# A change to a kernel

A Trainium2 kernel in Tile. Each change is traced through the code before it is run; then its result is given, and at the end why.

## The inputs

From the reference program:

~~~python
D_MODEL = 1024
BATCH = 1
SEQ = 256
DEPTH = 2
N_META = 16
BLOCK = 128
PAD = BLOCK - N_META
MLA_HEADS = 8
MLA_NOPE = 64
MLA_ROPE = 32
MLA_QK = MLA_NOPE + MLA_ROPE
MLA_V = 64
Q_LORA = 384
KV_LORA = 256
ROPE_BASE = 10000.0
FOX_HEADS = 8
FOX_DIM = 64
CONV_WIDTH = 3
D_FF = 4 * D_MODEL
EPS = 1e-6
NEG = -1e30
N_EVEN = (DEPTH + 1) // 2
N_ODD = DEPTH // 2
ATTN_SPLITS = (Q_LORA, KV_LORA, MLA_ROPE, FOX_HEADS * FOX_DIM, FOX_HEADS * FOX_DIM, FOX_HEADS * FOX_DIM, FOX_HEADS)
ATTN_IN = Q_LORA + KV_LORA + MLA_ROPE + 3 * FOX_HEADS * FOX_DIM + FOX_HEADS
MIX_OUT = MLA_HEADS * MLA_V + FOX_HEADS * FOX_DIM
N_MIXERS = 2
N_ATTN_LAYERS = (DEPTH + 1) // 2
N_MLSTM_LAYERS = DEPTH // 2
DA_HEADS = 8
DA_HEAD_DIM = 64
DA_V_DIM = 2 * DA_HEAD_DIM
DA_PROJ = 3 * DA_HEADS * 2 * DA_HEAD_DIM
Q_BLOCK = 128
REL_BUCKETS = 32
REL_MAX_DIST = 128
ML_HEADS = 4
ML_V_DIM = D_MODEL // ML_HEADS
ML_QK_DIM = ML_V_DIM // 2
ML_CHUNK = 64
CONV_WIDTH_2 = 4
D_FF_2 = 4 * D_MODEL
def setup_inputs(seed=0):
    out = dict(first_inputs(seed))
    for name, value in second_inputs(seed + 1).items():
        if name != "x":
            out[name + "_2"] = value
    return out
def setup_inputs(seed=0):
    import zlib
    import numpy as np
    out = dict(_drawn_inputs(seed))
    spreads = {}
    factors = {'g_mix': 3.331,
     'g_mlp': 3.057,
     'g_cq': 8.0,
     'g_ckv': 8.0,
     'g_q_mla': 8.0,
     'g_k_mla': 8.0,
     'g_q_fox': 8.0,
     'g_k_fox': 8.0,
     'b_forget': 64.0,
     'attn_lambda_q1_2': 200.0,
     'attn_lambda_k1_2': 3.395,
     'attn_lambda_q2_2': 23.208,
     'mlstm_norm_2': 13.216,
     'mlstm_b_i_2': 200.0,
     'mlstm_conv_b_2': 200.0,
     'mlstm_head_norm_2': 128.321,
     'rel_bias_2': 4.664,
     'attn_norm_2': 8.0,
     'attn_lambda_k2_2': 8.0,
     'attn_subln_2': 8.0,
     'mlp_norm_2': 8.0,
     'mlstm_conv_w_2': 4.613}
    for name, (base, spread) in spreads.items():
        noise = np.random.default_rng([zlib.crc32(name.encode()), seed]).standard_normal(out[name].shape)
        drawn = base * np.exp(spread * noise) if base else spread * noise
        out[name] = __import__('jax').numpy.asarray(drawn.astype(out[name].dtype))
    for name, factor in factors.items():
        out[name] = (out[name] * factor).astype(out[name].dtype)
    return out
~~~

## The kernel

This version passes the check below. Parts that the changes do not touch are left out, as marked.

~~~python
from contextlib import ExitStack
import concourse.bass as bass
import concourse.tile as tile
from concourse import mybir
F32 = mybir.dt.float32
F32R = mybir.dt.float32r
AF = mybir.ActivationFunctionType
ALU = mybir.AluOpType
AX = mybir.AxisListType
PSUM = bass.MemoryType.PSUM
DRAM = bass.MemoryType.DRAM
P = 128
D = 1024
NC8 = D // P
SEQ = 256
NMETA = 16
T = SEQ + NMETA
NM = 14
TM = T - NM
EPS = 1e-6
NEG = -1e30
LOW = -3.0e38
WBLK = 16
WG = 4
LAMBDA_INIT = 0.2
HOLD = 32
LAG = 4
HOLDN = 32
CUT_ATTN, CUT_DIFF = 4, 5
FOX_ORDER = (4, 5, 6, 7, 0, 1, 2, 3)
FOX_FIRST = 3
TOKCH = ((0, 16), (16, 128), (144, 128))
VEC_COLS = (
# ... lines 34 to 40 left out
VOFF = {}
# ... lines 42 to 45 left out
NVEC = _o
CST_COLS = (
# ... lines 48 to 50 left out
COFF = {}
# ... lines 52 to 55 left out
NCST = _o
BL = 384
X_HOME = 32
U_HOMES = (0, 8, 8, 0)
HOME = 8
BASE_TAGS = ("acc", "sq", "r_lg", "r_y", "r_t")
def queue_behind(tc, later, earlier):
    tc.add_manual_dep(
        later.ins, earlier.ins.name,
        mybir.DependencyInfo(mybir.DependencyClass.NoSync, mybir.DependencyReason.DATA),
        reason="issue order")
def starts_after(tc, later, earlier):
    tc.add_manual_dep(
        later.ins, earlier.ins.name,
        mybir.DependencyInfo(mybir.DependencyClass.Sync, mybir.DependencyReason.DATA),
        reason="both banks free")
class Weights:
    def __init__(self, tc, stream, rawp, wsp):
        self.tc, self.nc, self.stream, self.rawp, self.wsp = tc, tc.nc, stream, rawp, wsp
        self.held = (0, 0, None, None)
        self.pos = 0
        self.shared = False
        self.n = 0
    def _ensure(self):
        nc = self.nc
        if self.pos % WBLK == 0 and self.pos:
            self.raw = self.rawp.tile([P, WBLK * P], F32, name="raw")
            nc.sync.dma_start(self.raw, self.stream[self.pos // WBLK])
        if self.pos % WG == 0:
            o = (self.pos % WBLK) * P
            src = self.raw[:, o:o + WG * P]
            self.hi = self.wsp.tile([P, WG * P], F32R, name="whi")
            self.lo = self.wsp.tile([P, WG * P], F32R, name="wlo")
# ... lines 89 to 97 left out
    def hold(self, act, dve, skip):
        self.held = (self.pos + skip, self.pos + skip + HOLDN, act, dve)
    def first(self, i):
        if i == 0:
            self.raw = self.rawp.tile([P, WBLK * P], F32, name="raw")
        cs = slice(i * WG * P, (i + 1) * WG * P)
        self.nc.sync.dma_start(self.raw[:, cs], self.stream[0][:, cs])
    def one(self):
        self._ensure()
        o = (self.pos % WG) * P
        self.pos += 1
        return self.hi[:, o:o + P], self.lo[:, o:o + P]
    def wide(self):
        assert self.pos % WG == 0
        self._ensure()
        self.pos += WG
        return self.hi, self.lo
class Model:
    def __init__(self, ctx, tc, ins, out, tap=None):
        self.tc, self.nc, self.ins, self.out = tc, tc.nc, ins, out
        nc = self.nc
        self.v, self.s, self.g, self.te = nc.vector, nc.scalar, nc.gpsimd, nc.tensor
        self.tap = tap or (lambda name, ap: None)
        self.cp = ctx.enter_context(tc.tile_pool(name="cp", bufs=1))
        self.bp = ctx.enter_context(tc.tile_pool(name="bp", bufs=2))
        rawp = ctx.enter_context(tc.tile_pool(name="rawp", bufs=3))
        wsp = ctx.enter_context(tc.tile_pool(name="wsp", bufs=6))
        self.pd = ctx.enter_context(tc.tile_pool(name="pd", bufs=3, space=PSUM))
        self.ps = ctx.enter_context(tc.tile_pool(name="ps", bufs=2, space=PSUM))
        self.px = ctx.enter_context(tc.tile_pool(name="px", bufs=2, space=PSUM))
        self.py = ctx.enter_context(tc.tile_pool(name="py", bufs=1, space=PSUM))
        self.W = Weights(tc, ins["wstream"], rawp, wsp)
    def vec(self, name, i=0, p0=0, p1=P):
        o = VOFF[name] + i
        return self.vecs[p0:p1, o:o + 1]
    def cst(self, name, p0=0, p1=P):
        o = COFF[name]
        w = dict(CST_COLS)[name]
        return self.consts[p0:p1, o:o + w]
    def sel(self, rows, h):
        return self.cst("ident", 0, rows)[:, h:h + 1].to_broadcast([rows, P])
    def dtile(self, n, rows=P):
        t = self.pd.tile([P, 512], F32, name="d")
        return t[0:rows, 0:n]
    def xtile(self, n, rows=P):
        t = self.px.tile([P, 512], F32, name="x")
        return t[0:rows, 0:n]
    def stile(self):
        return self.ps.tile([P, 512], F32, name="s")
    def ytile(self, n, rows=P):
        t = self.py.tile([P, 512], F32, name="y")
        return t[0:rows, 0:n]
    def tmp(self, tag, n, rows=P, bufs=None, dt=F32, width=None):
        pool = self.bp if tag in BASE_TAGS else self.tp
        t = pool.tile([P, width or n], dt, tag=tag, name=tag, **({"bufs": bufs} if bufs else {}))
        return t[0:rows, 0:n]
    def mm3(self, pt, w, ah, al, first, last):
        wh, wl = w
        te = self.te
        te.matmul(pt, wh, ah, start=first, stop=False)
        te.matmul(pt, wh, al, start=False, stop=False)
        te.matmul(pt, wl, ah, start=False, stop=last)
    def bank(self, kinds, i, n):
        k = kinds[i] if i < len(kinds) else 'd'
        return {'d': self.dtile, 'x': self.xtile, 'y': self.ytile, 's': lambda n: self.stile()[:, 0:n]}[k](n)
    def group(self, ah, al, n, pt=None):
        if pt is None:
            pt = self.dtile(n)
        K = len(ah)
        for k in range(K):
            self.mm3(pt, self.W.one(), ah[k], al[k], k == 0, k == K - 1)
        return pt
    def split(self, out_h, out_l, src, scale=None):
        if scale is None:
            self.s.activation(out=out_h, in_=src, func=AF.Copy)
            self.v.tensor_tensor(out=out_l, in0=src, in1=out_h.bitcast(F32), op=ALU.subtract)
        else:
            self.s.activation(out=out_h, in_=src, func=AF.Copy, scale=scale)
            self.v.scalar_tensor_tensor(
                out=out_l, in0=src, scalar=scale, in1=out_h.bitcast(F32), op0=ALU.mult, op1=ALU.subtract)
    def rsqrt(self, out, src, scale=1.0, eps=(None, 0.0), mul=1.0, k=-40):
        rows, n = src.shape[0], src.shape[-1]
        lg = self.tmp("r_lg", n, rows, width=T)
        y = self.tmp("r_y", n, rows, width=T)
        t = self.tmp("r_t", n, rows, width=T)
        back = 2.0 ** (k // 2)
        kw = {} if eps[0] is None else {"bias": eps[0][0:rows]}
        self.s.activation(out=lg, in_=src, func=AF.Ln, scale=scale * 2.0 ** k, **kw)
        i1 = self.s.activation(out=y, in_=lg, func=AF.Exp, scale=-0.5)
        self.v.scalar_tensor_tensor(
            out=t, in0=y, scalar=-0.5 * mul * scale * 2.0 ** k * back, in1=y, op0=ALU.mult, op1=ALU.mult)
        self.v.scalar_tensor_tensor(out=t, in0=src, scalar=eps[1], in1=t, op0=ALU.add, op1=ALU.mult)
        i2 = self.v.scalar_tensor_tensor(out=out, in0=t, scalar=1.5 * mul * back, in1=y, op0=ALU.add, op1=ALU.mult)
        return i1, i2
    def eps_for(self, scale):
        return (self.eps, EPS / scale)
    def new_x(self, n, gain):
        self.xn = n
        self.acc = None
        o, pitch = (X_HOME, SEQ) if n == SEQ else (0, T)
        both = [self.xall[:, o + i * pitch:o + i * pitch + n] for i in range(2 * NC8)]
        self.xh, self.xl = both[:NC8], both[NC8:]
    def prep_first(self, c, h, gain, pst):
        n = self.xn
        self.split(self.xh[c], self.xl[c], h, self.vec(gain, c))
        sq = self.tmp("sq", n, width=T, bufs=4)
        if c % 3 == 1:
            self.s.activation(out=sq, in_=h, func=AF.Square)
        else:
            (self.g if c % 3 else self.v).tensor_tensor(out=sq, in0=h, in1=h, op=ALU.mult)
        self.te.matmul(pst, self.ones, sq, start=c == 0, stop=c == NC8 - 1)
# ... lines 209 to 225 left out
    def stats(self, pst=None):
        n = self.xn
        if pst is None:
            pst = self.xtile(n)
            self.v.tensor_tensor(out=self.acc, in0=self.sq7, in1=self.acc, op=ALU.add)
            self.te.matmul(pst, self.ones, self.acc, start=True, stop=True)
        rs = self.cp.tile([P, n], F32, tag="rs", name="rs", bufs=2, padded_shape=[P, T])
        i1, i2 = self.rsqrt(rs, pst, 1.0 / D, self.eps_for(1.0 / D))
        self.W.hold(i1, i2, HOLD)
        self.rs = rs
        return pst
    def tok_rs(self, chunks):
        rt = self.cp.tile([P, 4], F32, tag="rt", name="rt", bufs=2)
        row = self.dp.tile([1, T], F32, name="rs_row", bufs=2)
        end = chunks[-1][0] + chunks[-1][1]
        self.nc.sync.dma_start(row[:, 0:end], self.rs[0:1, 0:end])
        for i, (o, n) in enumerate(chunks):
            self.nc.sync.dma_start(rt[0:n, i:i + 1], row[0, o:o + n].unsqueeze(1))
        return rt
    def mlp(self, hv, n, after, home, extra=None):
        with self.tc.tile_pool(name="mlp", bufs=1) as mp, self.tc.tile_pool(name="mtp", bufs=2) as self.tp:
            self.mp = mp
            rs = self.rs
            K = 4 * NC8
            if home:
                mp.tile([P, home], F32, name="uhome")
            uh = [mp.tile([P, n], F32R, name=f"uh{m}") for m in range(K)]
            ul = [mp.tile([P, n], F32R, name=f"ul{m}") for m in range(K)]
# ... lines 254 to 266 left out
    def finish(self, ah, al, hv):
        te, v, s = self.te, self.v, self.s
        ident = self.cst("ident")
        K = len(ah)
        half = 4 * P
        fgain = self.mp.tile([P, D], F32, name="fgain")
        self.nc.sync.dma_start(fgain, self.ins["fgain"].partition_broadcast(P))
        ss = self.mp.tile([P, 2, 2], F32, name="ss")
        hg = [self.mp.tile([P, D], F32, name=f"hg{i}") for i in range(2)]
        sq = self.mp.tile([P, half], F32, name="hsq")
        part = self.mp.tile([P, 2, 2], F32, name="part")
        rt = self.mp.tile([P, 3, 2], F32, name="frt")
# ... lines 279 to 306 left out
            def passes(i, k):
                pt, ts = pts[i], slice(i * P, i * P + P)
                xh, xl = ah[k][:, ts], al[k][:, ts]
                wh, wl = ws[k]
                te.matmul(pt, xh, wh, start=k == 0, stop=False)
                te.matmul(pt, xh, wl, start=False, stop=False)
                te.matmul(pt, xl, wh, start=False, stop=k == K - 1)
                if k == 0:
                    for c in range(4):
                        te.matmul(pt[:, c * P:c * P + P], hv[4 * b + c][:, ts], ident, start=False, stop=False)
# ... lines 317 to 327 left out
    def project(self, ah, al, hv, n, after, cut=None, spare=False):
        for lo, hi in (((0, cut), (cut, len(ah))) if cut else ((0, len(ah)),)):
            last = hi == len(ah)
            for m in range(NC8):
                pt = self.stile()[:, 0:n] if spare and last and m in (3, 4) else None
                pt = self.group(ah[lo:hi], al[lo:hi], n, pt)
                self.v.tensor_tensor(out=hv[m], in0=pt, in1=hv[m], op=ALU.add)
                if last:
                    after(m)
    def norm_after(self, hv, n, gain, short=False):
        def after(m):
            if m == 0:
                self.new_x(n, gain)
            self.prep(m, hv[m], gain, short)
        return after
    def values(self, ah, al, chunks, evac):
        pts = [self.dtile(512, n) for _, n in chunks]
        K = len(ah)
        for k in range(K):
            wh, wl = self.W.wide()
            for (o, n), pt in zip(chunks, pts):
                xh, xl = ah[k][:, o:o + n], al[k][:, o:o + n]
                self.te.matmul(pt, xh, wh, start=k == 0, stop=False)
                self.te.matmul(pt, xh, wl, start=False, stop=False)
                self.te.matmul(pt, xl, wh, start=False, stop=k == K - 1)
        for i, pt in enumerate(pts):
            evac(i, pt)
    def attention(self, hv):
        with ExitStack() as c2:
            ap = c2.enter_context(self.tc.tile_pool(name="ap", bufs=1))
            self.tp = c2.enter_context(self.tc.tile_pool(name="atp", bufs=2))
# ... lines 359 to 362 left out
            v, s, g, te = self.v, self.s, self.g, self.te
            ident, ones = self.cst("ident"), self.ones
            oh = [ap.tile([P, TM], F32R, name=f"oh{c}") for c in range(8)]
            ol = [ap.tile([P, TM], F32R, name=f"ol{c}") for c in range(8)]
            def latent_proj(nch, cols, ahs, als, n):
                cs = []
                pts = [self.bank("dddss", c if cols == 0 else 2 + c, n) for c in range(nch)]
                K = len(ahs)
# ... lines 371 to 377 left out
                for pt in pts:
                    t = self.tmp("sq8", n, bufs=8, width=T)
                    v.tensor_tensor(out=t, in0=pt, in1=rs[:, cols:], op=ALU.mult)
                    cs.append(t)
                return cs
            def latent_norm(cs, gain, n):
                nch = len(cs)
                pst = self.xtile(n)
                for c in range(nch):
# ... lines 387 to 396 left out
                for c in range(nch):
                    t = cs[c]
                    v.scalar_tensor_tensor(out=t, in0=t, scalar=self.vec(gain, c), in1=b, op0=ALU.mult, op1=ALU.mult)
                    h_ = ap.tile([P, n], F32R, name=f"{gain}h{c}")
                    l_ = ap.tile([P, n], F32R, name=f"{gain}l{c}")
                    self.split(h_, l_, t)
                    oh_.append(h_)
                    ol_.append(l_)
                return oh_, ol_
            lat_kv = latent_proj(2, 0, xh, xl, T)
            lat_q = latent_proj(3, NM, xq, xql, TM)
            self.nc.sync.dma_start(self.consts, self.ins["consts"])
            kvh, kvl = latent_norm(lat_kv, "g_ckv", T)
            cqh, cql = latent_norm(lat_q, "g_cq", TM)
            pm = self.group(xh, xl, T)
            tabq = ap.tile([P, TM], F32, name="tabq")
            g.tensor_scalar(out=tabq, in0=self.cst("tab")[:, NM:], scalar1=self.vec("gq_mla"), scalar2=None, op0=ALU.mult)
            tabk = ap.tile([P, T], F32, name="tabk")
            g.tensor_scalar(out=tabk[64:], in0=self.cst("tab", 64), scalar1=self.vec("gk_rope", 0, 64), scalar2=None, op0=ALU.mult)
            kp = self.tmp("qsq", T)
            v.tensor_tensor(out=kp[64:], in0=pm[64:], in1=rs[64:], op=ALU.mult)
            fl = self.tmp("row", T, 8, bufs=4)
            v.tensor_tensor(out=fl, in0=pm[0:8], in1=rs[0:8], op=ALU.mult)
            sqpe = ap.tile([P, T], F32, name="sqpe")
            s.activation(out=sqpe[64:], in_=kp[64:], func=AF.Square)
            v.tensor_tensor(out=kp[64:], in0=kp[64:], in1=tabk[64:], op=ALU.mult)
            krp = self.xtile(T)
            te.matmul(krp, self.cst("dup", 64), kp[64:], start=True, stop=True)
            krot = tabk
            s.activation(out=krot[64:], in_=krp[64:], func=AF.Copy)
# ... lines 427 to 429 left out
            cumd = self.dp.tile([8, T], F32, name="cumd")
            self.nc.sync.dma_start(cumd, cum)
            sync = self.nc.sync
            fsq = [None] * 8
            fraw = [None] * 8
            kfd = self.dp.tile([16, T], F32, name="kfd")
            def fox_groups(js):
                for j in js:
                    n = T if j >= 4 else TM
                    pt = self.group(xh, xl, T) if j >= 4 else self.group(xq, xql, TM)
                    fraw[j] = ap.tile([P, n], F32, name=f"fqk{j}")
                    fsq[j] = self.tmp("sq8", n, bufs=8, width=T)
                    s.activation(out=fsq[j], in_=pt, func=AF.Square)
                    s.activation(out=fraw[j], in_=pt, func=AF.Copy, scale=self.vec("gk_fox") if j >= 4 else self.gqf8)
            def fox_norm():
                pf = self.xtile(T, 16)
                for i, j in enumerate(FOX_ORDER):
                    dst = pf if j >= 4 else pf[:, NM:]
                    te.matmul(dst, self.cst("self")[:, j * 16:j * 16 + 16], fsq[j], start=i == 0, stop=i == 7)
                fv16 = self.tmp("row", T, 16, bufs=4)
                v.scalar_tensor_tensor(out=fv16, in0=pf, scalar=1.0 / 64, in1=self.epsv, op0=ALU.mult, op1=ALU.add)
                kf = self.tmp("row", T, 16, bufs=4)
                self.rsqrt(kf, fv16)
                sync.dma_start(kfd, kf)
            fox_groups(FOX_ORDER[:FOX_FIRST])
            kss, ksq = [], []
            for j in range(4):
# ... lines 457 to 460 left out
                s.activation(out=q, in_=pt, func=AF.Square)
                kss.append(ks)
                ksq.append(q)
            psk = self.xtile(T, 8)
            for j in range(4):
                te.matmul(psk, self.cst("selk")[:, j * 8:j * 8 + 8], ksq[j], start=j == 0, stop=False)
            te.matmul(psk, self.cst("selpe", 64), sqpe[64:], start=False, stop=True)
            kap = self.tmp("row", T, 8, bufs=4)
            self.rsqrt(kap, psk, 1.0 / 96, self.eps_for(1.0 / 96))
            kapd = self.dp.tile([8, T], F32, name="kapd")
            sync.dma_start(kapd, kap)
            QT = []
            pq = self.ps.tile([P, 512], F32, name="s")
            qm = ap.tile([96, 2, 8], F32, name="qm")
            for h in range(8):
                pt = self.group(cqh, cql, TM)
                qt = ap.tile([P, TM], F32, name=f"qt{h}")
# ... lines 478 to 481 left out
                    te.matmul(pq[:, b * 8 + h:b * 8 + h + 1], q[0:96, 2 + b * P:2 + b * P + P], ones[0:96, 0:1], start=True, stop=True)
                g.tensor_copy(qm[:, :, h], q[0:96, 0:2])
                QT.append(qt)
            te.matmul(pq[0:2, 16:32], ones[0:96, 0:2], qm.rearrange("p t h -> p (t h)"), start=True, stop=True)
            rq = ap.tile([P, 16], F32, name="rq")
            rqm = ap.tile([2, 8], F32, name="rqm")
            self.rsqrt(rq, pq[:, 0:16], 1.0 / 96, self.eps_for(1.0 / 96), mul=-kv_scale)
            ssm = ap.tile([2, 8], F32, name="ssm")
            v.tensor_scalar(out=rqm, in0=pq[0:2, 24:32], scalar1=ident[0:2, 1:2], scalar2=None, op0=ALU.mult)
            v.scalar_tensor_tensor(out=ssm, in0=pq[0:2, 16:24], scalar=ident[0:2, 0:1], in1=rqm, op0=ALU.mult, op1=ALU.add)
            self.rsqrt(rqm, ssm, 1.0 / 96, self.eps_for(1.0 / 96), mul=kv_scale)
            KT = []
            for h in range(8):
                kt = ap.tile([P, T], F32, name=f"kt{h}")
                sync.dma_start(kt, kapd[h].partition_broadcast(P))
                r = 64 * (h % 2)
                v.tensor_tensor(out=kt[0:64], in0=kt[r:r + 64], in1=kss[h // 2][r:r + 64], op=ALU.mult)
                v.tensor_tensor(out=kt[64:], in0=kt[64:], in1=krot[64:], op=ALU.mult)
                KT.append(kt)
            def value_tiles(name):
                vd = ap.tile([P, 512], F32, name=f"{name}d")
                g.memset(vd, 0.0)
                return vd, ap.tile([P, 2, 512], F32, name=name)
            def token_values():
                vd, vt = value_tiles("vm")
                vdr = vd.rearrange("p (c e d) -> p c e d", e=2, d=64)
                def ev(i, pt):
                    if i:
                        s.activation(out=vt[:, i - 1], in_=pt, func=AF.Copy)
                        return
                    pr = pt.rearrange("p (c e d) -> p c e d", e=2, d=64)
                    for e in range(2):
                        s.activation(out=vdr[32 * e:32 * e + 16, :, e], in_=pr[:, :, e], func=AF.Copy)
                self.values(kvh, kvl, TOKCH, ev)
                return vd, vt
            def turned_values():
                vd, vt = value_tiles("vf")
                for c in range(4):
                    pt = self.group(xh, xl, T)
                    t = self.tmp("vft", T)
                    v.tensor_tensor(out=t, in0=pt, in1=rs, op=ALU.mult)
                    x = self.stile()
                    cs = slice(c * P, c * P + P)
                    for i in range(2):
                        te.transpose(x[:, i * P:i * P + P], t[:, 16 + i * P:16 + i * P + P], ident)
                    te.transpose(x[0:16, 2 * P:3 * P], t[:, 0:16], ident)
                    s.activation(out=vt[:, :, cs], in_=x[:, 0:2 * P].rearrange("p (i d) -> p i d", i=2), func=AF.Copy)
                    for e in range(2):
                        s.activation(out=vd[32 * e:32 * e + 16, c * P + 64 * e:c * P + 64 * e + 64],
                                     in_=x[0:16, 2 * P + 64 * e:2 * P + 64 * e + 64], func=AF.Copy)
                return vd, vt
            def minis(score, scale, banks, gate=None):
                sm_ = ap.tile([2, 4, 2, 32], F32, tag="mini_s", name="mini_s")
                g.memset(sm_, 0.0)
                sv = sm_[:, :, :, 0:16]
                bk = {'y': self.ytile, 'x': self.xtile, 'd': self.dtile, 's': lambda n, r: self.stile()[0:r, 0:n]}
                pms = [bk[b](64 * (3 - len(banks)), 2) for b in banks]
                pms = pms if len(pms) == 2 else [pms[0][:, 0:64], pms[0][:, 64:]]
                for e in range(2):
                    pm_ = pms[e].rearrange("p (h k) -> p h k", h=4)
                    for h in range(e, 8, 2):
                        score(pm_[:, h // 2, :], h)
                    if scale is not None:
                        sc_ = scale.rearrange("p (h e) -> p e h", e=2)[:, e].unsqueeze(2).to_broadcast([2, 4, 16])
                        v.tensor_tensor(out=sv[:, :, e], in0=pm_, in1=sc_, op=ALU.mult)
                    else:
                        v.tensor_tensor(out=sv[:, :, e], in0=pm_, in1=gate[:, :, e], op=ALU.subtract)
                mx = ap.tile([2, 4, 2], F32, tag="mini_m", name="mini_m")
                mxb = mx.unsqueeze(3).to_broadcast([2, 4, 2, 16])
                mk = self.cst("mmask", 0, 2).unsqueeze(1).unsqueeze(1).to_broadcast([2, 4, 2, 16])
                v.tensor_tensor(out=sv, in0=sv, in1=mk, op=ALU.add)
                v.tensor_reduce(out=mx, in_=sv, op=ALU.max, axis=AX.X)
                v.tensor_tensor(out=sv, in0=sv, in1=mxb, op=ALU.subtract)
                s.activation(out=sv, in_=sv, func=AF.Exp)
                v.tensor_reduce(out=mx, in_=sv, op=ALU.add, axis=AX.X)
                v.reciprocal(out=mx, in_=mx)
                v.tensor_tensor(out=sv, in0=sv, in1=mxb, op=ALU.mult)
                pt_ = self.ytile(8, 48)
                for j in range(4):
                    te.matmul(pt_[:, 2 * j:2 * j + 2], sm_[:, j].rearrange("p e k -> p (e k)")[:, 0:48], ident[0:2, 0:2], start=True, stop=True)
                res = ap.tile([48, 8], F32, name="mini_p", bufs=2)
                v.tensor_copy(res, pt_)
                return res
            mask = self.cst("maskb")
            p0s = [ap.tile([P, TM], F32, name=f"p0{i}") for i in range(2)]
            for p0 in p0s:
                g.memset(p0, 0.0)
            self.last_reduce = None
            def pair(j, score, scale, masks, vals, mini, oc):
                vd, vt = vals
                mn = self.tmp("mn", 4)
                sm_ = self.tmp("sm", 4)
                rc = self.tmp("rc", 4)
                pn = self.tmp("pn", 112)
                g.memset(pn, 0.0)
                pTs = []
                scs = [self.stile(), self.stile()]
                score(scs, j)
                for e in range(2):
                    h = 2 * j + e
                    sc = scs[e]
                    mk = masks(h)
                    pe_ = self.tmp("pexp", 416, bufs=3)
                    for i, (o, n) in enumerate(((0, 144), (144, 272))):
                        dst = pe_[:, o:o + n]
                        c = 2 * e + i
                        self.last_reduce = v.tensor_tensor_reduce(
                            out=dst, in0=sc[:, o:o + n], in1=mk[i], scale=scale(h, i), scalar=3.0e38,
                            op0=ALU.add, op1=ALU.min, accum_out=mn[:, c:c + 1])
                        s.activation(out=dst, in_=dst, func=AF.Exp, scale=-1.0, bias=mn[:, c:c + 1], accum_out=sm_[:, c:c + 1])
                    r2 = rc[:, 2 * e:2 * e + 2]
                    v.reciprocal(out=r2, in_=sm_[:, 2 * e:2 * e + 2])
                    for i, (o, n) in enumerate(((0, 144), (144, 272))):
                        r = r2[:, i:i + 1]
                        v.tensor_scalar(out=pe_[:, o + 16:o + n], in0=pe_[:, o + 16:o + n], scalar1=r, scalar2=None, op0=ALU.mult)
                        v.tensor_scalar(out=pn[:, i * 64 + e * 32:i * 64 + e * 32 + 16], in0=pe_[:, o:o + 16], scalar1=r, scalar2=None, op0=ALU.mult)
                    x = self.xtile(512)
                    te.transpose(x[:, 0:P], pe_[:, 16:144], ident)
                    te.transpose(x[:, P:2 * P], pe_[:, 160:288], ident)
                    te.transpose(x[:, 2 * P:384], pe_[:, 288:416], ident)
                    pT = self.tmp("pT", 384, bufs=3)
                    s.activation(out=pT, in_=x[:, 0:384], func=AF.Copy)
                    pTs.append(pT)
                p0 = p0s[j % 2]
                v.tensor_copy(p0[0:48, 0:2], mini[:, 2 * j:2 * j + 2])
                bank = self.bank("yxyxyxys", oc, 512)
                mt, po = bank[0:112, 384:512], bank[:, 0:TM]
                te.transpose(mt, pn, ident)
                for i in range(2):
                    s.activation(out=p0[0:48, 2 + i * P:2 + i * P + P], in_=mt[64 * i:64 * i + 48], func=AF.Copy)
                te.matmul(po, vd[:, j * P:j * P + P], p0, start=True, stop=False)
                for i, (o, ks) in enumerate(((2, slice(0, 256)), (130, slice(256, 384)))):
                    for e in range(2):
                        cs = slice((2 * j + e) * 64, (2 * j + e) * 64 + 64)
                        te.matmul(po[64 * e:64 * e + 64, o:], vt[:, i, cs], pTs[e][:, ks], start=False, stop=i == 1)
                self.split(oh[oc], ol[oc], po)
            def score_mla_mini(dst, h):
                te.matmul(dst, QT[h][:, 0:2], KT[h][:, 0:16], start=True, stop=True)
            def score_mla(scs, j):
                for e in range(2):
                    h = 2 * j + e
                    te.matmul(scs[e][:, 0:144], QT[h][:, 2:130], KT[h][:, 0:144], start=True, stop=True)
                    te.matmul(scs[e][:, 144:416], QT[h][:, 130:], KT[h], start=True, stop=True)
            def fox_mm(dst, h, q0, q1, n):
                r = 64 * (h % 2)
                return te.matmul(dst, fraw[h // 2][r:r + 64, q0 - NM:q1 - NM], fraw[4 + h // 2][r:r + 64, 0:n], start=True, stop=True)
            def score_fox_mini(dst, h):
                fox_mm(dst, h, 14, 16, 16)
            def score_fox(scs, j):
                before = None
                for o, n, q0 in ((0, 144, 16), (144, T, 144)):
                    for e in range(2):
                        mm = fox_mm(scs[e][:, o:o + n], 2 * j + e, q0, q0 + P, n)
                        if before is not None:
                            queue_behind(self.tc, mm, before)
                        elif self.last_reduce is not None:
                            starts_after(self.tc, mm, self.last_reduce)
                        before = mm
            def gate_mask(h):
                mk = self.tmp("fmk", 416, bufs=3)
                fb = mk[:, 144:]
                sync.dma_start(fb, cumd[h].partition_broadcast(P))
                g.tensor_tensor(out=mk[:, 0:144], in0=mask[:, T - 144:], in1=fb[:, 0:144], op=ALU.subtract)
                g.tensor_tensor(out=fb, in0=mask, in1=fb, op=ALU.subtract)
                return mk[:, 0:144], fb
            gate2 = ap.tile([2, 4, 2, 16], F32, name="gate2")
            sync.dma_start(gate2, cumd.rearrange("(h e) t -> h e t", e=2)[:, :, 0:16].partition_broadcast(2))
            def fox_scale():
                for j in (4, 0, 5, 1, 6, 2, 7, 3):
                    n = T if j >= 4 else TM
                    bc = self.tmp("fbc", n, bufs=3, width=T)
                    for e in range(2):
                        sync.dma_start(bc[64 * e:64 * e + 64], kfd[2 * j + e, T - n:].partition_broadcast(64))
                    g.tensor_tensor(out=fraw[j], in0=bc, in1=fraw[j], op=ALU.mult)
            vm = token_values()
# ... lines 657 to 659 left out
            for j in range(4):
                pair(j, score_mla, lambda h, i: rq[:, i * 8 + h:i * 8 + h + 1], lambda h: (mask[:, T - 144:], mask), vm, mini_m, j)
            fox_scale()
            mini_f = minis(score_fox_mini, None, "ys", gate2)
            vf = turned_values()
            for j in range(4):
                pair(j, score_fox, lambda h, i: -1.0, gate_mask, vf, mini_f, 4 + j)
            for c in range(8):
                self.tap(f"o{c}", oh[c].bitcast(F32))
            self.W.shared = True
            self.project(oh, ol, hv, TM, self.norm_after(hv, TM, "g_mlp0", True), CUT_ATTN, True)
            self.W.shared = False
    def log_sigmoid_setup(self, x, bias, rows, n):
        a = self.tmp("ls_a", n, rows, width=T, bufs=1)
        v, s = self.v, self.s
        p0 = x.shape[0]
        assert p0 == rows
        v.tensor_scalar(out=x, in0=x, scalar1=bias, scalar2=None, op0=ALU.add)
        s.activation(out=a, in_=x, func=AF.Abs)
        s.activation(out=a, in_=a, func=AF.Exp, scale=-1.0)
        last = s.activation(out=a, in_=a, func=AF.Ln, bias=self.one[0:rows])
        v.scalar_tensor_tensor(out=x, in0=x, scalar=0.0, in1=a, op0=ALU.min, op1=ALU.subtract)
        return last
    def conv(self, hv, hn):
        v, s, g = self.v, self.s, self.g
        with self.tc.tile_pool(name="cvp", bufs=1) as ap, self.tc.tile_pool(name="ctp", bufs=2) as self.tp:
            rs = self.rs
            rs2 = ap.tile([P, TM], F32, name="rs2")
# ... lines 688 to 691 left out
            for c in range(NC8):
# ... lines 693 to 707 left out
                h_ = ap.tile([P, SEQ], F32R, name=f"cvh{c}")
                l_ = ap.tile([P, SEQ], F32R, name=f"cvl{c}")
                self.split(h_, l_, o)
                oh.append(h_)
                ol.append(l_)
            self.project(oh, ol, hn, SEQ, self.norm_after(hn, SEQ, "g_mlp1", True))
    def bias_setup(self):
        v, g, te, nc, ins = self.v, self.g, self.te, self.nc, self.ins
        self.one_p = self.mp
        onehot = self.one_p.tile([32, BL], F32, name="onehot")
        nc.gpsimd.dma_start(onehot, ins["onehot"])
        negrow = self.one_p.tile([8, BL], F32, name="negrow")
        nc.gpsimd.dma_start(negrow, ins["negrow"])
        relb = self.one_p.tile([32, 8], F32, name="relb")
        nc.gpsimd.dma_start(relb, ins["relb"])
        pb = self.xtile(BL, 8)
        te.matmul(pb, relb, onehot, start=True, stop=True)
        br = self.one_p.tile([8, BL], F32, name="br")
        v.scalar_tensor_tensor(out=br, in0=pb, scalar=8.0, in1=negrow, op0=ALU.mult, op1=ALU.add)
        self.brd = self.dp.tile([8, BL], F32, name="brd")
        nc.sync.dma_start(self.brd, br)
        pl = self.xtile(2)
        pr = self.tmp("lamp", 2, 64)
# ... lines 731 to 735 left out
        lam = self.tmp("lam_", 4)
        v.tensor_tensor(out=lam[:, 0:1], in0=le[:, 0:1], in1=le[:, 1:2], op=ALU.subtract)
        v.tensor_scalar(out=lam[:, 0:1], in0=lam[:, 0:1], scalar1=LAMBDA_INIT, scalar2=None, op0=ALU.add)
        v.tensor_scalar(out=lam[:, 1:2], in0=lam[:, 0:1], scalar1=-1.0, scalar2=None, op0=ALU.mult)
        v.tensor_tensor(out=lam[:, 2:3], in0=lam[:, 0:1], in1=lam[:, 1:2], op=ALU.max)
        v.tensor_scalar(out=lam[:, 2:3], in0=lam[:, 2:3], scalar1=1.0, scalar2=None, op0=ALU.max)
        self.cw = self.cp.tile([P, 2], F32, name="cw")
        v.reciprocal(out=self.cw[:, 0:1], in_=lam[:, 2:3])
        v.tensor_tensor(out=self.cw[:, 1:2], in0=lam[:, 1:2], in1=self.cw[:, 0:1], op=ALU.mult)
        self.oeps = self.cp.tile([P, 1], F32, name="oeps")
        self.oeps1 = self.cp.tile([P, 1], F32, name="oeps1")
# ... lines 747 to 750 left out
    def diff(self, hv):
        v, s, g, te, nc = self.v, self.s, self.g, self.te, self.nc
        with self.tc.tile_pool(name="dap", bufs=1) as ap, self.tc.tile_pool(name="dap2", bufs=3) as ap2, self.tc.tile_pool(name="dtp", bufs=2) as self.tp:
# ... lines 754 to 757 left out
            for h in range(8):
                b = ap.tile([P, SEQ], F32, name=f"bt{h}")
                row = self.brd[h, 0:SEQ]
                nc.sync.dma_start(b, bass.AP(tensor=row.tensor, offset=row.offset, ap=[[1, P], [1, SEQ]]))
                bt.append(b)
            sub8 = ap.tile([P, 1], F32, name="sub8")
            v.tensor_scalar(out=sub8, in0=self.vec("subln"), scalar1=1.0 - LAMBDA_INIT, scalar2=None, op0=ALU.mult)
            ident = self.cst("ident")
            oh = [ap.tile([P, SEQ], F32R, name=f"doh{c}") for c in range(8)]
            ol = [ap.tile([P, SEQ], F32R, name=f"dol{c}") for c in range(8)]
            vt = [[None, None], [None, None]]
            def maps(h):
                half = h // 4
                if h % 4 == 0:
                    def ev(i, pt):
                        vt[half][i] = ap.tile([P, 512], F32, name=f"dv{half}{i}")
                        s.activation(out=vt[half][i], in_=pt, func=AF.Copy, scale=rt[:, i:i + 1])
                    self.values(self.xh, self.xl, chunks, ev)
                qk = []
                for nm in ("dq", "dk"):
                    pt = self.group(self.xh, self.xl, SEQ, self.bank("dy", 2 * h + (nm == "dk"), SEQ))
                    t = ap2.tile([P, SEQ], F32, name=nm)
                    v.tensor_tensor(out=t, in0=pt, in1=rs, op=ALU.mult)
                    qk.append(t)
                q, k = qk
                fl = bt[h][:, 0:SEQ]
# ... lines 784 to 790 left out
                sm_ = self.tmp("dsm", 4)
                pe_ = self.tmp("dpe", 768)
                for m in range(2):
                    for i, (src, o, n, mk) in enumerate((
                            (sm2[m][:, 0:P], m * P, P, b8[:, P:]),
                            (sm2[m][:, P:P + SEQ], 256 + m * SEQ, SEQ, b8))):
                        dst = pe_[:, o:o + n]
                        c = m * 2 + i
                        v.tensor_tensor_reduce(
                            out=dst, in0=src, in1=mk, scale=-0.125, scalar=3.0e38,
                            op0=ALU.add, op1=ALU.min, accum_out=mn[:, c:c + 1])
                        s.activation(out=dst, in_=dst, func=AF.Exp, scale=-1.0, bias=mn[:, c:c + 1], accum_out=sm_[:, c:c + 1])
# ... lines 803 to 808 left out
                for i, (o0, o1, o, n) in enumerate(((0, P, 0, P), (SEQ, 2 * SEQ, P, SEQ))):
                    (g, v)[i].tensor_scalar(out=pe_[:, o1:o1 + n], in0=pe_[:, o1:o1 + n], scalar1=rc[:, 2 + i:3 + i], scalar2=None, op0=ALU.mult)
                    v.scalar_tensor_tensor(out=at[:, o:o + n], in0=pe_[:, o0:o0 + n], scalar=rc[:, i:i + 1],
                                           in1=pe_[:, o1:o1 + n], op0=ALU.mult, op1=ALU.add)
# ... lines 813 to 841 left out
    def mlstm(self, hv):
        v, s, g, te, nc = self.v, self.s, self.g, self.te, self.nc
        with self.tc.tile_pool(name="map", bufs=1) as ap, self.tc.tile_pool(name="mltp", bufs=2) as self.tp:
# ... lines 845 to 848 left out
            ig = ap.tile([4, SEQ], F32, name="ig")
            v.tensor_tensor(out=ig, in0=pg[0:4], in1=rs[0:4], op=ALU.mult)
            v.tensor_scalar(out=ig, in0=ig, scalar1=self.vec("b_i", 0, 0, 4), scalar2=None, op0=ALU.add)
            lf = ap.tile([4, SEQ], F32, name="lf")
# ... lines 853 to 855 left out
            def sigmoid(out, in_):
                sig.append(s.activation(out=out, in_=in_, func=AF.Sigmoid))
                queue_behind(self.tc, sig[-1], ls)
            bb = ap.tile([4, SEQ], F32, name="bb")
# ... lines 860 to 862 left out
            mj = ap.tile([4, SEQ], F32, name="mj")
            v.tensor_tensor_scan(out=mj, data0=lf, data1=ig, initial=0.0, op0=ALU.add, op1=ALU.max)
            aa = ap.tile([4, SEQ + P], F32, name="aa")
            v.tensor_tensor(out=aa[:, 0:SEQ], in0=ig, in1=bb, op=ALU.subtract)
            v.tensor_scalar(out=aa[:, SEQ:], in0=aa[:, 0:P], scalar1=bb[:, P - 1:P], scalar2=None, op0=ALU.add)
            bm = ap.tile([4, SEQ], F32, name="bm")
            v.tensor_tensor(out=bm, in0=bb, in1=mj, op=ALU.subtract)
            em = ap.tile([4, SEQ], F32, name="em")
            self.s.activation(out=em, in_=mj, func=AF.Exp, scale=-1.0)
            rows = self.dp.tile([1, 8 * SEQ], F32, name="gate_rows")
# ... lines 873 to 875 left out
            bmb = ap.tile([P, 4, SEQ], F32, name="bmb")
            emb = ap.tile([P, 4, SEQ], F32, name="emb")
            nc.sync.dma_start(bmb, rows[0, 0:4 * SEQ].partition_broadcast(P).rearrange("p (h t) -> p h t", h=4))
            nc.sync.dma_start(emb, rows[0, 4 * SEQ:].partition_broadcast(P).rearrange("p (h t) -> p h t", h=4))
            bmc = ap.tile([P, 4, SEQ], F32, name="bmc")
# ... lines 881 to 883 left out
            at = ap.tile([P, 12], F32, name="at")
            def gate_columns():
                pa = self.xtile(12)
                for i in range(3):
                    te.matmul(pa[:, i * 4:i * 4 + 4], aa[:, i * P:i * P + P], ident[0:4, 0:4], start=True, stop=True)
                v.tensor_copy(at, pa)
            qk, og = [None] * 8, []
            for i in range(16):
# ... lines 892 to 898 left out
                if i % 2 == 0:
                    v.tensor_tensor(out=x[:, 0:SEQ], in0=pt, in1=rs, op=ALU.mult)
                    t = ap.tile([P, SEQ], F32, name=f"mlo{c}")
# ... lines 902 to 914 left out
                t = ap.tile([P, SEQ], F32, name=f"mlqk{c}")
# ... lines 916 to 921 left out
    def mlstm_heads(self, hv, ap, rt, qk, og, bmb, bmc, emb, at, ld):
        v, s, g, te, nc = self.v, self.s, self.g, self.te, self.nc
        chunks = ((0, P), (P, P))
        ident, causal = self.cst("ident"), self.cst("causal")
        vt = [[None, None], [None, None]]
        def vals(half):
            def ev(i, pt):
                vt[half][i] = ap.tile([P, 512], F32, name=f"mv{half}{i}")
                s.activation(out=vt[half][i], in_=pt, func=AF.Copy, scale=rt[:, i:i + 1])
            self.values(self.xh, self.xl, chunks, ev)
        oh = [ap.tile([P, SEQ], F32R, name=f"moh{c}") for c in range(8)]
        ol = [ap.tile([P, SEQ], F32R, name=f"mol{c}") for c in range(8)]
        qscale = float(P) ** -0.5
        def weigh(dst, sc, l0, l1):
            te.matmul(dst, l0, sc[:, 0:SEQ], start=True, stop=False)
            te.matmul(dst[:, P:], l1, sc[:, SEQ:], start=False, stop=True)
        def exp(**kw):
            queue_behind(self.tc, s.activation(**kw), ld)
        def scores(h):
# ... lines 941 to 947 left out
            sc = ap.tile([P, 384], F32, name=f"ml_sc{h}")
# ... lines 949 to 954 left out
            rd = ap.tile([P, SEQ], F32, name=f"ml_rd{h}")
# ... lines 956 to 984 left out
    def run(self):
        nc, tc, ins = self.nc, self.tc, self.ins
        v, s, g = self.v, self.s, self.g
        with ExitStack() as ctx:
            self.dp = ctx.enter_context(tc.tile_pool(name="dp", bufs=1, space=DRAM))
            self.nc.scalar.preload_act_table_set("natural_log_exp_and_others")
            cp = self.cp
            self.vecs = cp.tile([P, NVEC], F32, name="vecs")
            nc.sync.dma_start(self.vecs, ins["vecs"])
            ht = [cp.tile([P, T], F32, name=f"ht{c}") for c in range(NC8)]
# ... lines 995 to 998 left out
            self.consts = cp.tile([P, NCST], F32, name="consts")
            self.ones = cp.tile([P, P], F32, name="ones")
            v.memset(self.ones, 1.0)
            self.onesrow = cp.tile([8, T], F32, name="onesrow")
            g.memset(self.onesrow, 1.0)
            self.eps = cp.tile([P, 1], F32, name="eps")
            v.memset(self.eps, EPS * 2.0 ** -40)
            self.one = cp.tile([P, 1], F32, name="one")
            v.memset(self.one, 1.0)
            self.gqf8 = cp.tile([P, 1], F32, name="gqf8")
            v.tensor_scalar(out=self.gqf8, in0=self.vec("gq_fox"), scalar1=0.125, scalar2=None, op0=ALU.mult)
            cp.tile([P, HOME], F32, name="home")
            self.xall = cp.tile([P, 2 * NC8 * T], F32R, name="xall")
# ... lines 1012 to 1016 left out
            self.epsv = cp.tile([16, T], F32, name="epsv")
# ... lines 1018 to 1041 left out
def build(tc, ins, out, tap=None):
    with ExitStack() as ctx:
        Model(ctx, tc, ins, out, tap).run()
# ... lines 1045 to 1050 left out
    def group(w, cols):
        w = w[:, cols]
        for k in range(w.shape[0] // P):
            tiles.append(w[k * P:(k + 1) * P])
    def wide(w, c0):
        for k in range(w.shape[0] // P):
            for i in range(4):
                tiles.append(w[k * P:(k + 1) * P, c0 + i * P:c0 + (i + 1) * P])
    def cols(c0, n=P):
        return slice(c0, c0 + n)
    def mlp(up, down, turned=False):
        for m in range(32):
            group(up, cols(m * P))
        if turned:
            wide(down, 0)
            wide(down, 512)
            return
        for m in range(8):
            group(down, cols(m * P))
    def proj(w, cut=None):
        for part in ((w[:cut * P], w[cut * P:]) if cut else (w,)):
            for m in range(8):
                group(part, cols(m * P))
# ... lines 1074 to 1086 left out
    def fox(js):
        for j in js:
            group(wi, cols(o_fk + (j - 4) * P if j >= 4 else o_fq + j * P))
# ... lines 1090 to 1140 left out
    def put(name, rows, arr):
        arr = arr.reshape(arr.shape[0], -1)
        vecs[rows:rows + arr.shape[0], VOFF[name]:VOFF[name] + arr.shape[1]] = arr
    def chunked(vec):
        return vec.reshape(-1, P).T
# ... lines 1146 to 1172 left out
    def cput(name, arr, r0=0):
        consts[r0:r0 + arr.shape[0], COFF[name]:COFF[name] + arr.shape[1]] = arr
# ... lines 1175 to 1212 left out
def kernel(**inputs):
# ... lines 1214 to 1219 left out
    for name, arr in packed.items():
        arr = np.ascontiguousarray(arr)
        arrays[f"in_{name}_dram"] = arr
        ins[name] = nc.dram_tensor(f"in_{name}_dram", arr.shape, mybir.dt.from_np(arr.dtype), kind="ExternalInput").ap()
    out = nc.dram_tensor("out_0_dram", (SEQ, D), F32, kind="ExternalOutput").ap()
# ... lines 1225 to 1230 left out
~~~

## The check

Each version is built for the chip and then run in the instruction-level simulator with its race detector on. The run must end, and the outputs must be finite and agree with the reference within bounds. A version can fail by a data race, a semaphore race, a deadlock, NaN or inf, wrong values, a read of memory that it has not written, or a refusal by the build. The simulator fills memory that was never written with NaN and refuses most reads of bytes that still belong to an earlier tile. Tile gives a tile its slot at its first write; tiles of one tag take their slots in the order in which the code first writes them, while other ready work may be reordered; a deadlock over slots is found when the kernel is built. The race detector takes semaphore waits and drains, with what follows from them, as order. Queue order serves between TensorE's matmuls and transposes, except in the row-tile case below; on another engine it does not order a compute instruction's write after an earlier compute instruction's read, whatever the distance. It also counts as data races, when nothing orders them, two engines on one PSUM bank and 32-partition quadrant, reads included; two matmuls from different row tiles of one tiling mode into one bank and quadrant; and two Pool instructions in which different Q7 cores both read or both write the same 16 partitions, the cores being counted from each operand's start partition. A wait on an engine's compute instruction covers its earlier compute instructions. Most reads of SBUF or PSUM bytes last written under another tensor's name are refused, padding included.

## Change 1, to the kernel above

~~~diff
--- before.py
+++ after.py
@@ -469,7 +469,15 @@
             self.rsqrt(kap, psk, 1.0 / 96, self.eps_for(1.0 / 96))
             kapd = self.dp.tile([8, T], F32, name="kapd")
             sync.dma_start(kapd, kap)
-            QT = []
+            mask = self.cst("maskb")
+            def gate_mask(h):
+                mk = ap.tile([P, 416], F32, name=f"fmk{h}")
+                fb = mk[:, 144:]
+                sync.dma_start(fb, cumd[h].partition_broadcast(P))
+                g.tensor_tensor(out=mk[:, 0:144], in0=mask[:, T - 144:], in1=fb[:, 0:144], op=ALU.subtract)
+                g.tensor_tensor(out=fb, in0=mask, in1=fb, op=ALU.subtract)
+                return mk[:, 0:144], fb
+            QT, gmasks = [], []
             pq = self.ps.tile([P, 512], F32, name="s")
             qm = ap.tile([96, 2, 8], F32, name="qm")
             for h in range(8):
@@ -482,6 +490,7 @@
                     te.matmul(pq[:, b * 8 + h:b * 8 + h + 1], q[0:96, 2 + b * P:2 + b * P + P], ones[0:96, 0:1], start=True, stop=True)
                 g.tensor_copy(qm[:, :, h], q[0:96, 0:2])
                 QT.append(qt)
+                gmasks.append(gate_mask(h))
             te.matmul(pq[0:2, 16:32], ones[0:96, 0:2], qm.rearrange("p t h -> p (t h)"), start=True, stop=True)
             rq = ap.tile([P, 16], F32, name="rq")
             rqm = ap.tile([2, 8], F32, name="rqm")
@@ -562,18 +571,17 @@
                 res = ap.tile([48, 8], F32, name="mini_p", bufs=2)
                 v.tensor_copy(res, pt_)
                 return res
-            mask = self.cst("maskb")
             p0s = [ap.tile([P, TM], F32, name=f"p0{i}") for i in range(2)]
-            for p0 in p0s:
-                g.memset(p0, 0.0)
+            pns = [ap.tile([P, P], F32, name=f"pn{i}") for i in range(2)]
+            for t in p0s + pns:
+                g.memset(t, 0.0)
             self.last_reduce = None
             def pair(j, score, scale, masks, vals, mini, oc):
                 vd, vt = vals
                 mn = self.tmp("mn", 4)
                 sm_ = self.tmp("sm", 4)
                 rc = self.tmp("rc", 4)
-                pn = self.tmp("pn", 112)
-                g.memset(pn, 0.0)
+                pn = pns[j % 2]
                 pTs = []
                 scs = [self.stile(), self.stile()]
                 score(scs, j)
@@ -594,7 +602,9 @@
                     for i, (o, n) in enumerate(((0, 144), (144, 272))):
                         r = r2[:, i:i + 1]
                         v.tensor_scalar(out=pe_[:, o + 16:o + n], in0=pe_[:, o + 16:o + n], scalar1=r, scalar2=None, op0=ALU.mult)
-                        v.tensor_scalar(out=pn[:, i * 64 + e * 32:i * 64 + e * 32 + 16], in0=pe_[:, o:o + 16], scalar1=r, scalar2=None, op0=ALU.mult)
+                    v.tensor_tensor(out=pn.rearrange("p (i c) -> p i c", i=2)[:, :, e * 32:e * 32 + 16],
+                                    in0=pe_[:, 0:288].rearrange("p (i c) -> p i c", i=2)[:, :, 0:16],
+                                    in1=r2.unsqueeze(2).to_broadcast([P, 2, 16]), op=ALU.mult)
                     x = self.xtile(512)
                     te.transpose(x[:, 0:P], pe_[:, 16:144], ident)
                     te.transpose(x[:, P:2 * P], pe_[:, 160:288], ident)
@@ -606,7 +616,7 @@
                 v.tensor_copy(p0[0:48, 0:2], mini[:, 2 * j:2 * j + 2])
                 bank = self.bank("yxyxyxys", oc, 512)
                 mt, po = bank[0:112, 384:512], bank[:, 0:TM]
-                te.transpose(mt, pn, ident)
+                te.transpose(mt, pn[:, 0:112], ident)
                 for i in range(2):
                     s.activation(out=p0[0:48, 2 + i * P:2 + i * P + P], in_=mt[64 * i:64 * i + 48], func=AF.Copy)
                 te.matmul(po, vd[:, j * P:j * P + P], p0, start=True, stop=False)
@@ -637,13 +647,6 @@
                         elif self.last_reduce is not None:
                             starts_after(self.tc, mm, self.last_reduce)
                         before = mm
-            def gate_mask(h):
-                mk = self.tmp("fmk", 416, bufs=3)
-                fb = mk[:, 144:]
-                sync.dma_start(fb, cumd[h].partition_broadcast(P))
-                g.tensor_tensor(out=mk[:, 0:144], in0=mask[:, T - 144:], in1=fb[:, 0:144], op=ALU.subtract)
-                g.tensor_tensor(out=fb, in0=mask, in1=fb, op=ALU.subtract)
-                return mk[:, 0:144], fb
             gate2 = ap.tile([2, 4, 2, 16], F32, name="gate2")
             sync.dma_start(gate2, cumd.rearrange("(h e) t -> h e t", e=2)[:, :, 0:16].partition_broadcast(2))
             def fox_scale():
@@ -663,7 +666,7 @@
             mini_f = minis(score_fox_mini, None, "ys", gate2)
             vf = turned_values()
             for j in range(4):
-                pair(j, score_fox, lambda h, i: -1.0, gate_mask, vf, mini_f, 4 + j)
+                pair(j, score_fox, lambda h, i: -1.0, lambda h: gmasks[h], vf, mini_f, 4 + j)
             for c in range(8):
                 self.tap(f"o{c}", oh[c].bitcast(F32))
             self.W.shared = True
~~~

### Trace

1. The diff in order.
 - `mask` and `gate_mask` move to after the `kapd` write. The tile becomes `ap.tile([P, 416], F32, name=f"fmk{h}")`, eight names in a bufs=1 pool.
 - The QT loop appends `gate_mask(h)` for h = 0..7: one sync DMA and two Pool subtracts each.
 - `pns` adds two [P, 128] tiles in `ap`, memset once on Pool; `pn` is now `pns[j % 2]`.
 - Two `tensor_scalar` writes to `pn` become one `tensor_tensor` with a broadcast `r2`.
 - The transpose reads `pn[:, 0:112]`.
 - The old `gate_mask`, tag "fmk" with bufs=3, goes; fox pairs read `gmasks[h]`.

2. Names and first reads. `cumd` is written by `sync.dma_start(cumd, cum)`, above the new reads. `self.consts` is loaded after `lat_q`, also earlier. Each `fmk{h}` has its columns 144:416 written by the DMA, then 0:144 by the first subtract from `fb[:, 0:144]`, then `fb` in place. The first subtract reads fb columns before the second overwrites them; Tile tracks that overlap. Every column is written before a pair reads it.

3. `pn` contents. Does dropping the per-pair memset leave stale columns? For e=0 the write covers 0:16 and 64:80; for e=1 it covers 32:48 and 96:112. The same columns are rewritten in every pair, and the gaps 16:32, 48:64, 80:96 keep the zero from the single memset. The transpose reads 0:112, all written. Reuse at j and j+2 puts a vector write after a TensorE read, a dependency Tile records on the tile.

4. Operand shapes of the new `tensor_tensor`. `pn` viewed as (i c) has pitch 64, so i=1, e=1 starts at 96, matching the old `i * 64 + e * 32`. `pe_[:, 0:288]` has pitch 144, so i=1 reads 144:160, matching `o = 144`. `r2` is [P, 2] broadcast to [P, 2, 16]. All are SBUF on partition 0, fp32, on VectorE. The scalings in the loop touch 16:144 and 160:416, apart from those reads. This closes legal and equal in value.

5. Order of the Pool work. The subtracts follow `g.tensor_copy(qm[:, :, h], ...)` and use all 128 partitions from partition 0, so each Q7 core stays on its own partitions. With eight distinct names no slot is waited for, so no slot cycle arises. The removed memset took along only its wait on the earlier transpose, which now attaches to the `tensor_tensor` write.

6. Space. The growth is 8 × 1664 − 3 × 1664 = 8320 bytes per partition, plus `pn` going from 2 × 448 to 2 × 512, another 128: 8448 in all. Is there room? A floor is formed from printed tiles only, without padding (TM = 258 gives 1032, T = 272 gives 1088).
 - `cp`: ht 8704; xall 2·8·272·4 = 17408; ones 512; onesrow 1088; epsv 1088; rs 2176; consts at least ident 128 + tab 272 + maskb 272 + dup 128 + self 128 + selk 32 + selpe 8 + mmask 16 = 984 columns, 3936. Sum 34912.
 - Weights: rawp 3 × 8192 = 24576; whi and wlo 2 × 6 × 2048 = 24576. Sum 49152.
 - `bp`: sq 4 × 1088 = 4352; r_lg, r_y, r_t 6 × 1088 = 6528. Sum 10880.
 These come to 94944.

7. `ap` before the change: oh and ol 16 × 1032 = 16512; g_ckv 4 × 1088 = 4352; g_cq 6 × 1032 = 6192; tabq, tabk, sqpe 3208; fqk 4 × 1088 + 4 × 1032 = 8480; qt 8256; kt 8704; vm and vf with their d tiles 2 × 2048 + 2 × 4096 = 12288; mini_s 1024; gate2 512; p0 2064; small ones about 250. Sum 71842. The four `kss` tiles, T wide and all live until the KT loop, are allocated in left-out lines; 4 × 1088 = 4352 is likely, making 76194.

8. `tp` before the change: sq8 8704; qsq 2176; row 4352; vft 2176; pexp 4992; pT 4608; fmk 4992; fbc 3264; pn 896; mn, sm, rc about 100. Sum 36260.
 Total before: 94944 + 76194 + 36260 = 207398, without vecs, acc (2 × 1088 if its count is the pool's), ls_a, causal, slot padding or unseen temporaries.
 The Trainium skill gives 224 KiB per partition less 16 KiB of descriptor scratch, about 208 KiB, or 212992. So the earlier version fits with at most 5594 bytes to spare, and less with the omitted tiles.

9. After the change the floor is 207398 + 8448 = 215846, which is 2854 above 212992. Could an overestimate bring it back? The only unprinted item counted is `kss` at 4352. Taking it out gives 211494. Can `kss` live in an already counted tag? sq8 has eight slots; `fox_groups(FOX_ORDER[:FOX_FIRST])` holds three for `fsq` until `fox_norm`. `qsq` has two slots, too few for four tiles live at once. A tile under an old name remains possible, as `krot = tabk` shows.

10. Even in that case the omitted items count: vecs with several eight-column gains, acc at up to 2176, causal at 512 or more, 32-byte padding on 37 TM-wide tiles at 24 bytes each (888), and ls_a at 1088 if the forget gate uses it. Together those exceed the 1498 bytes that 211494 would leave. All the pools are open together while `attention` runs: `cp`, `bp`, `rawp`, `wsp` for the whole model, `ap` and `atp` inside, so the sum is the real demand.

11. Weighing. Values, order, names and slots close in steps 2 to 5. What remains is the SBUF total: eight resident masks replace three rotating ones, in a partition already near its limit. This is met at build time on every schedule. The residual doubt lies in unseen allocations and the exact usable size. The forecast is a refusal by the build for want of SBUF space.

Verdict before the run: the build refuses it (chance of passing: 20 in 100).

### Result

The version was refused by the build.

~~~text
ValueError: Not enough space for pool "atp" with 34 kb per partition, max_allocated=0 in MemoryType.SB. There was 26.53125 kb per partition left
  Pool allocated at kernel.py:358
  line 1229, in kernel: build(tc, ins, out)
  line 1046, in build: with ExitStack() as ctx:
~~~

## Trying a fix

Step 9 found this. Pool "atp" needs 34 kb and 26.53125 kb remain, so 7648 bytes are missing. A repair must supply them while all eight masks stay resident; eight latent tiles, finished before the first pair, can lend their slots.

~~~diff
--- before.py
+++ after.py
@@ -398,6 +398,7 @@
                     t = cs[c]
                     v.scalar_tensor_tensor(out=t, in0=t, scalar=self.vec(gain, c), in1=b, op0=ALU.mult, op1=ALU.mult)
-                    h_ = ap.tile([P, n], F32R, name=f"{gain}h{c}")
-                    l_ = ap.tile([P, n], F32R, name=f"{gain}l{c}")
+                    w = 416 if gain == "g_cq" or c == 0 else n
+                    h_ = ap.tile([P, w], F32R, tag=f"{gain}h{c}", name=f"{gain}h{c}")[:, 0:n]
+                    l_ = ap.tile([P, w], F32R, tag=f"{gain}l{c}", name=f"{gain}l{c}")[:, 0:n]
                     self.split(h_, l_, t)
                     oh_.append(h_)
@@ -472,5 +473,6 @@
             mask = self.cst("maskb")
             def gate_mask(h):
-                mk = ap.tile([P, 416], F32, name=f"fmk{h}")
+                tag = ("g_cqh0", "g_cql0", "g_cqh1", "g_cql1", "g_cqh2", "g_cql2", "g_ckvh0", "g_ckvl0")[h]
+                mk = ap.tile([P, 416], F32R, tag=tag, name=f"fmk{h}").bitcast(F32)
                 fb = mk[:, 144:]
                 sync.dma_start(fb, cumd[h].partition_broadcast(P))
@@ -478,5 +480,5 @@
                 g.tensor_tensor(out=fb, in0=mask, in1=fb, op=ALU.subtract)
                 return mk[:, 0:144], fb
-            QT, gmasks = [], []
+            QT = []
             pq = self.ps.tile([P, 512], F32, name="s")
             qm = ap.tile([96, 2, 8], F32, name="qm")
@@ -491,5 +493,4 @@
                 g.tensor_copy(qm[:, :, h], q[0:96, 0:2])
                 QT.append(qt)
-                gmasks.append(gate_mask(h))
             te.matmul(pq[0:2, 16:32], ones[0:96, 0:2], qm.rearrange("p t h -> p (t h)"), start=True, stop=True)
             rq = ap.tile([P, 16], F32, name="rq")
@@ -661,4 +662,5 @@
             fox_groups(FOX_ORDER[FOX_FIRST:])
             fox_norm()
+            gmasks = [gate_mask(h) for h in range(8)]
             for j in range(4):
                 pair(j, score_mla, lambda h, i: rq[:, i * 8 + h:i * 8 + h + 1], lambda h: (mask[:, T - 144:], mask), vm, mini_m, j)
~~~

Sharing saves six slots of at least 1032 bytes and two of 1088: 8368 against 7648, so at least 720 remain. The masks are now built after the printed latent reads and before the first pair, so each slot wait points backwards and no cycle arises. New risks are the F32 view of an F32R tile as a DMA target, the shared tags, and a fault that the refusal hid. Chance of passing: 80 in 100.

The patched version passed the check.

The run bears out that the shared slots close the shortfall, that the `F32` view of an `F32R` tile serves as a DMA target, and that no second fault stops this version; it was not run on a chip. The patch cures the fault for the check: eight masks still stand before the first pair. It gives up building them inside the `QT` loop, so each now also waits for a latent tile's last reader.

## Why change 1 failed

The rule is in the message: a pool must fit in what the earlier ones leave. The passing patch bears out slot sharing by tag: tiles of one tag share its slots, while separate names in a bufs=1 pool, given no tag or `bufs` of their own, each keep one. Before the change, the `bufs=3` rotation of the "fmk" tag held all the masks to three slots.

On a chip. The build refuses this version, so no program exists and nothing reaches a chip.

The trace in hindsight. Steps 6 to 9 decided it: the net growth in bytes, set against the room left; the message gives what "atp" needs and what is left, 7648 bytes apart, with which that growth agrees if the earlier kernel had 800 bytes to spare. The sums of steps 6 to 9 recount correctly. Apart from the guessed 4352 for `kss`, they are floors: step 8 lists 36260 for `atp`, while the message implies 40704 before the change, so about 4444 bytes there lay in uncounted tiles and slot padding. Step 8's room of "at most 5594 bytes" counts the guessed `kss` (without them it is 9946), so it was not a proven bound; the actual room lies within it. Step 7's four `kss` tiles and most of step 10's omitted items rested on left-out lines; the result settles that the total exceeds the limit, not where `kss` lives.

To carry over. When a change alters the slots of a pool, as when rotating tiles of one tag become separately named tiles in a bufs=1 pool, add up the net growth in bytes over all the pools open together and compare it with the room the earlier version had left.
